# A change to a kernel

A Trainium2 kernel in raw Bass for eight cores. Each change is traced through the code before it is run; then its result is given, and at the end why.

## The inputs

From the reference program:

~~~python
D_MODEL = 2048
BATCH = 4
SEQ = 2048
DEPTH = 1
MEM_LEN = 256
HEAD_DIM = 128
POOL_WINDOWS = (2, 4, 8, 16)
POOL_WIDTH = D_MODEL // 4
POOL_GROUP = POOL_WIDTH // len(POOL_WINDOWS)
ATTN_WIDTH = D_MODEL - POOL_WIDTH
DILATED_PAIRS = ((128, 1), (512, 4), (2048, 16))
ATTN_HEADS = ATTN_WIDTH // HEAD_DIM
HEADS_PER_GROUP = ATTN_HEADS // len(DILATED_PAIRS)
ATTN_OUT_WIDTH = HEADS_PER_GROUP * HEAD_DIM
IN_PROJ_WIDTH = POOL_WIDTH + 3 * ATTN_WIDTH
MIX_OUT_WIDTH = POOL_WIDTH + ATTN_OUT_WIDTH
CROSS_HEADS = 4
CROSS_HEAD_DIM = D_MODEL // CROSS_HEADS
D_FF = 11 * D_MODEL // 4
ROPE_THETA = 10000.0
EPS = 1e-6
BAND_BLOCK = 64
NEG = -1e30
def setup_inputs(seed: int = 0) -> dict:
    key = jax.random.key(seed)
    ks = jax.random.split(key, 24)
    def w(k, shape, fan_in):
        return jax.random.normal(k, shape, jnp.float32) * (fan_in ** -0.5)
    def gain(k, shape):
        return 1.0 + 0.05 * jax.random.normal(k, shape, jnp.float32)
    x = jax.random.normal(ks[0], (BATCH, SEQ, D_MODEL), jnp.float32)
    mem = jax.random.normal(ks[1], (BATCH, MEM_LEN, D_MODEL), jnp.float32)
    offs = jax.random.randint(ks[2], (BATCH, 1), 0, 1024, dtype=jnp.int32)
    positions = (jnp.arange(SEQ, dtype=jnp.int32)[None, :] + offs).astype(jnp.int32)
    L = DEPTH
    return {
        "x": x,
        "mem": mem,
        "positions": positions,
        "ffn1_norm": gain(ks[3], (L, D_MODEL)),
        "ffn1_w_gate": w(ks[4], (L, D_MODEL, D_FF), D_MODEL),
        "ffn1_w_up": w(ks[5], (L, D_MODEL, D_FF), D_MODEL),
        "ffn1_w_down": w(ks[6], (L, D_FF, D_MODEL), D_FF),
        "mix_norm": gain(ks[7], (L, D_MODEL)),
        "w_in": w(ks[8], (L, D_MODEL, IN_PROJ_WIDTH), D_MODEL),
        "pool_w": w(ks[9], (L, len(POOL_WINDOWS), POOL_GROUP, POOL_GROUP), POOL_GROUP),
        "pool_scale": gain(ks[10], (L, POOL_WIDTH)),
        "w_out": w(ks[11], (L, MIX_OUT_WIDTH, D_MODEL), MIX_OUT_WIDTH),
        "cross_norm": gain(ks[12], (L, D_MODEL)),
        "mem_norm": gain(ks[13], (L, D_MODEL)),
        "w_cq": w(ks[14], (L, D_MODEL, D_MODEL), D_MODEL),
        "w_ck": w(ks[15], (L, D_MODEL, D_MODEL), D_MODEL),
        "w_cv": w(ks[16], (L, D_MODEL, D_MODEL), D_MODEL),
        "w_co": w(ks[17], (L, D_MODEL, D_MODEL), D_MODEL),
        "ffn2_norm": gain(ks[18], (L, D_MODEL)),
        "ffn2_w_gate": w(ks[19], (L, D_MODEL, D_FF), D_MODEL),
        "ffn2_w_up": w(ks[20], (L, D_MODEL, D_FF), D_MODEL),
        "ffn2_w_down": w(ks[21], (L, D_FF, D_MODEL), D_FF),
        "final_norm": gain(ks[22], (D_MODEL,)),
    }
~~~

## The kernel

This version passes the check below. Parts that the changes do not touch are left out, as marked.

~~~python
import numpy as np
import concourse.bass as bass
import concourse.mybir as mybir
from concourse.bass_utils import run_bass_kernel_spmd
F32 = mybir.dt.float32
BF16 = mybir.dt.bfloat16
I32 = mybir.dt.int32
AF = mybir.ActivationFunctionType
ALU = mybir.AluOpType
AX = mybir.AxisListType
D = 2048
NT = 1024
KC = 16
NF = 44
DFF = 5632
G = 11
# ... lines 17 to 31 left out
    def up(self, key, by=1):
        self.n += by
        self.table[key] = self.n
        return by
    def also(self, key):
        self.table[key] = self.n
    def at(self, key):
        return self.table.get(key, 1)
# ... lines 40 to 43 left out
    def wait_ge(self, count, value):
        if value > self.seen.get(count.name, 0):
            self.seen[count.name] = value
            self.e.wait_ge(count.h, value)
def ffn_order(gi):
    fs = list(range(gi * G, gi * G + G))
    if gi == 0:
        for hf in range(2):
# ... lines 52 to 55 left out
    for f in fs:
        for part in ('gate', 'up'):
            for hf in range(2):
                yield (part, f, hf)
def down_order(p, gi):
# ... lines 61 to 93 stand in the diff
    for t in range(tiles):
        steps.append(('score', j, g, t))
# ... lines 96 to 122 left out
    for part, f, hf in ffn_order(gi):
# ... lines 124 to 141 left out
        for hf in range(2):
            yield ('cw', oc, hf)
def program(nc, table):
    def din(name, shape, dt=F32):
        return nc.dram_tensor(name, list(shape), dt, kind="ExternalInput").ap()
    xT_own = din("xT_own", [D, NT])
    xT_oth = din("xT_oth", [D, NT])
    memT = din("memT", [D, 256])
    pos_own = din("pos_own", [128, NT], I32)
    pos_oth = din("pos_oth", [128, NT], I32)
    cst = din("cst", [128, 64])
# ... lines 153 to 159 stand in the diff
    w2gu = din("w2gu", [2 * NF, 128, KC * 128])
    w2d = din("w2d", [NG, KC, 128, G * 128])
# ... lines 162 to 169 left out
    outT = nc.dram_tensor("outT", [D, NT], F32, kind="ExternalOutput").ap()
    scr_k = nc.dram_tensor("scr_k", [12, 128, NT], BF16).ap()
    scr_a = nc.dram_tensor("scr_a", [2, 128, KC, 512], BF16).ap()
    scr_b = nc.dram_tensor("scr_b", [KC, 128, 8, 128], BF16).ap()
    scr_v = nc.dram_tensor("scr_v", [12, 128, 16, 128], BF16).ap()
    top = [SBUF0]
    def sb(name, shape, dt):
        size = {F32: 4, I32: 4, BF16: 2}[dt]
        for n in shape[1:]:
            size *= n
        at = top[0]
        top[0] = at + (size + 31) // 32 * 32
        assert top[0] <= 229344, name
        return nc.alloc_sbuf_tensor_at(name, list(shape), dt, offset=at)
    HB = sb("HB", [128, KC, NT], F32)
    XN = sb("XN", [128, KC, NT], BF16)
    WFM = [sb("wfm%d" % i, [128, KC, 128], BF16) for i in range(NWFM)]
    CST = sb("CST", [128, 64], F32)
# ... lines 188 to 199 stand in the diff
    COS2 = sb("COS2", [128, NT], F32)
    SIN2 = sb("SIN2", [128, NT], F32)
    shared = top[0]
    ACTB = [sb("actb%d" % i, [128, NT], BF16) for i in range(G)]
# ... lines 204 to 206 left out
    COS = sb("cos1", [128, NT], F32)
    SIN = sb("sin1", [128, NT], F32)
    angles_at = top[0]
    MN = sb("mn", [128, KC, 256], BF16)
    top[0] = made
    RSM = sb("rsm", [128, 256], F32)
    KVH = sb("kvh", [128, 4, 256], BF16)
# ... lines 214 to 220 left out
    OQF = [sb("qfo%d" % i, [128, 512], F32) for i in range(2)]
    OT1 = sb("t1o", [128, 512], F32)
    OT2 = sb("t2o", [128, 512], F32)
    KST = [sb("kst%d" % i, [128, NT], BF16) for i in range(2)]
    OVT = [sb("vts%d" % i, [128, NT], BF16) for i in range(2)]
    VST = [sb("vst%d" % i, [128, 16, 128], BF16) for i in range(2)]
    MF = [sb("mf%d" % i, [128, 4, 256], F32) for i in range(4)]
    SQM = [sb("sqm%d" % i, [128, 256], F32) for i in range(2)]
    ACM = sb("acm", [128, 256], F32)
# ... lines 230 to 233 left out
    QF = [sb("qfw%d" % i, [128, 512], F32) for i in range(2)]
    T1, T2 = SQG[0], SQG[1]
    QG = sb("qg", [128, 3, NT], BF16)
    KG = sb("kg", [128, 3, 2 * NT], BF16)
    VG = sb("vg", [128, 3, 16, 128], BF16)
# ... lines 239 to 245 left out
    UP = sb("up", [128, NT + 16], F32)
    A1 = sb("a1", [128, NT + 16], F32)
# ... lines 248 to 254 left out
    AQK = [sb("aqk%d" % i, [128, KC, 512], BF16) for i in range(2)]
    PX = [sb("px%d" % i, [128, 512], F32) for i in range(2)]
    PN = [sb("pn%d" % i, [128, 512], BF16) for i in range(2)]
# ... lines 258 to 261 left out
    PS = [nc.alloc_psum_tensor("ps%d" % i, [128, 512], F32) for i in range(8)]
    PSB = PS[7][:].bitcast(BF16)
    PSB3 = PSB.rearrange("p (t d) -> p t d", d=128)
    PSC3 = [PS[b][:].bitcast(BF16).rearrange("p (t d) -> p t d", d=128) for b in (6, 7)]
    pe_done = Count(nc, "pe_done", table)
    act_done = Count(nc, "act_done", table)
    dve_done = Count(nc, "dve_done", table)
    const_in = Count(nc, "const_in", table)
    x_in = [[Count(nc, "x_in%d_%d" % (c, hf), table) for hf in range(2)] for c in range(KC)]
    xo_in = [[Count(nc, "xo_in%d_%d" % (c, hf), table) for hf in range(2)] for c in range(KC // 2)]
# ... lines 272 to 274 left out
    mem_in = [Count(nc, "mem_in%d" % i, table) for i in range(4)]
# ... lines 276 to 280 left out
    ko_in = [Count(nc, "ko_in%d" % i, table) for i in range(3)]
    vo_in = [Count(nc, "vo_in%d" % i, table) for i in range(3)]
    k_out = [Count(nc, "k_out%d" % i, table) for i in range(2)]
    v_out = [Count(nc, "v_out%d" % i, table) for i in range(2)]
    out_out = Count(nc, "out_out", table)
    pe, act, dve, pool, sp = (Engine(e) for e in (nc.tensor, nc.scalar, nc.vector, nc.gpsimd, nc.sync))
    bank_of = table.setdefault('bank_of', {})
    emptied = table.setdefault('emptied', {})
    SCL = 128 ** -0.5
    SCC = 512 ** -0.5
    def hs(hf):
        return slice(hf * 512, (hf + 1) * 512)
    def tile_ap(buf2d, g, t):
        if g == 0:
            return buf2d[:, t * 128:(t + 1) * 128]
        if g == 1:
            r, lb = t // 2, t % 2
            return buf2d[:, 512 * lb + r:512 * lb + 512:4]
# ... lines 299 to 317 stand in the diff
            for t in range(8 if g < 2 else 2):
                att_index[j, g, t] = len(att_index)
    staged = {}
    for kind, hh, u in MEMORY:
        if kind in ('cq', 'co'):
            staged[kind, hh, u] = len(staged)
    norms = ['f1o', 'mixo', 'f1w', 'mixw', 'crs', 'f2', 'fin']
    RS = {name: RSS[i % 2] for i, name in enumerate(norms)}
    before = {name: norms[i - 1] for i, name in enumerate(norms) if i}
    gain_col = {'f1o': 0, 'mixo': 1, 'f1w': 0, 'mixw': 1, 'crs': 2, 'mem': 3, 'f2': 4, 'fin': 5}
    rope_keys = []
    for st in oth_order():
# ... lines 330 to 332 left out
    for st in mixer_order():
        if st[0] in 'qk':
            rope_keys.append(st)
    rope_index = {k: i for i, k in enumerate(rope_keys)}
# ... lines 337 to 344 stand in the diff
            before = tenant.get(b)
            tenant[b] = key
            bank_of[key] = b
            if before in emptied:
                which, value = emptied[before]
                pe.wait_ge(act_done if which == 'act' else dve_done, value)
            return PS[b]
        def next_bank(key, ring):
            b = rings[ring][turn[ring] % len(rings[ring])]
            turn[ring] += 1
            return open_bank(key, b)
        def weights():
            m = loads[0]
            loads[0] += 1
            s = m % NWFM
            pe.wait_ge(w_in[s], 16 * (m // NWFM + 1))
            return WFM[s]
        def used():
            pe_done.also(('wfm', loads[0] - 1))
# ... lines 364 to 374 left out
        def project(key, ring, wt, nk, rhs, w=512):
            ps = next_bank(key, ring)
            for k in range(nk):
                ins = nc.tensor.matmul(ps[:, 0:w], wt[:, k, :], rhs(k), start=k == 0, stop=k == nk - 1)
            ins.then_inc(pe_done.h, pe_done.up(key))
        def stat(name, hf, ring):
            ps = next_bank(('st', name, hf), ring)
            pe.wait_ge(dve_done, dve_done.at(('acc', name, hf)))
            nc.tensor.matmul(ps[:], ONF[:], ACC[:, hs(hf)], start=True, stop=True).then_inc(
                pe_done.h, pe_done.up(('st', name, hf)))
# ... lines 385 to 393 left out
        def memory(kind, hh, u):
# ... lines 395 to 407 left out
            else:
                flat = wt[:].rearrange("p k c -> p (k c)")
                for mt in range(2):
                    ps = next_bank((kind, hh, u, mt), 'F')
                    pe.wait_ge(dve_done, dve_done.at(('cv', hh, 3)))
                    for cc in range(4):
                        ins = nc.tensor.matmul(ps[:], KVH[:, cc, mt * 128:(mt + 1) * 128],
                                               flat[:, cc * 512:(cc + 1) * 512], start=cc == 0, stop=cc == 3)
# ... lines 416 to 429 stand in the diff
        def ffn(p, name):
# ... lines 431 to 467 left out
        def transposes(key, src, g, rows):
            open_bank(key, 7)
            for n, t in enumerate(rows):
                out = PSB[:, n * 128:(n + 1) * 128] if g < 2 else PSB[0:64, n * 128:(n + 1) * 128]
                ins = nc.tensor.transpose(out, tile_ap(src, g, t), IDB[:])
            ins.then_inc(pe_done.h, pe_done.up(key))
# ... lines 474 to 477 left out
        for st in oth_order():
            if st[0] in 'vk':
# ... lines 480 to 513 stand in the diff
            if st[0] in 'qkv':
                kind, j, g, hf = st
                if hf == 0:
                    wt = weights()
# ... lines 518 to 581 left out
        for st in cross_order():
# ... lines 583 to 612 left out
        for hf in range(2):
            stat('fin', hf, 'F')
    def scalar_program():
# ... lines 616 to 630 left out
        def gained(name, c, hf):
            col = gain_col[name] * KC + c
            nc.scalar.activation(out=XN[:, c, hs(hf)], in_=HB[:, c, hs(hf)], func=AF.Copy,
                                 scale=GN[:, col:col + 1]).then_inc(act_done.h, act_done.up(('xn', name, hf, c)))
# ... lines 635 to 686 left out
        ffn(0, 'f1o', 'mixo')
# ... lines 688 to 708 stand in the diff
            elif st[0] == 'k':
                hd, hf = st[1:]
                i = rope_index['ko', hd, hf]
# ... lines 712 to 722 stand in the diff
                sq('f1w', hf * KC + c, c, hf)
        end('oth')
        begin('oth')
# ... lines 726 to 731 stand in the diff
        emptied['st', 'mem', 0] = ('act', act_done.n)
        ffn(1, 'f1w', 'mixw')
        for hf in range(2):
            root('mixw', hf)
        for st in mixer_order():
            if st[0] in 'qk':
                kind, j, g, hf = st
# ... lines 739 to 747 left out
            elif st[0] == 'vt':
# ... lines 749 to 751 left out
                for rb in range(1 if g < 2 else 2):
                    act.wait_ge(pe_done, pe_done.at(('vt', j, g, rb)))
                    rows = slice(0, 128) if g < 2 else slice(0, 64)
                    nc.scalar.copy(out=VG[rows, g, rb * 8:(rb + 1) * 8, :], in_=PSB3[rows]).then_inc(
                        act_done.h, act_done.up(('vtc', j, g)))
                    emptied['vt', j, g, rb] = ('act', act_done.n)
# ... lines 758 to 764 stand in the diff
                nc.scalar.activation(out=PEX[i % 2][:, 0:w], in_=PS[bank_of[st]][:, 0:w], func=AF.Exp,
# ... lines 766 to 794 left out
        for st in cross_order():
# ... lines 796 to 823 left out
        for hf in range(2):
            root('fin', hf)
    def vector_program():
        V = nc.vector
        def own():
            dve.wait_ge(dve_done, dve_done.n)
# ... lines 830 to 834 left out
        def gained(name, c, hf):
            col = gain_col[name] * KC + c
            V.tensor_scalar(out=XN[:, c, hs(hf)], in0=HB[:, c, hs(hf)], scalar1=GN[:, col:col + 1], scalar2=None,
                            op0=ALU.mult).then_inc(dve_done.h, dve_done.up(('xn', name, hf, c)))
# ... lines 839 to 913 left out
        def angles():
            for n in range(4):
                tag, sl = 'ow'[n // 2], hs(n % 2)
                S, C = ((SIN, COS), (SIN2, COS2))[n // 2]
# ... lines 918 to 961 left out
        def scale_tables(name, S, C):
            for T in (C, S):
# ... lines 964 to 977 stand in the diff
            dve.wait_ge(act_done, act_done.at(('px', i)))
# ... lines 979 to 999 left out
        ffn(0, 'f1o', 'mixo')
# ... lines 1001 to 1050 stand in the diff
        ffn(1, 'f1w', 'mixw')
        inverse('mixw')
# ... lines 1053 to 1055 left out
        for st in mixer_order():
            if st[0] == 'v':
# ... lines 1058 to 1061 left out
                V.tensor_tensor(out=VTS[:, hs(hf)], in0=PS[bank_of[st]][:], in1=RS['mixw'][:, hs(hf)],
                                op=ALU.mult).then_inc(dve_done.h, dve_done.up(st))
                emptied[st] = ('dve', dve_done.n)
            elif st[0] == 'swap':
                kind, j, g, hf = st[1:]
                i = rope_index[st[1:]] % 2
                if j:
# ... lines 1069 to 1075 stand in the diff
                keys, vals, mcol, qw = score_tile(g, t)
                w = len(keys) * qw
# ... lines 1078 to 1109 left out
            elif st[0] == 'merge':
# ... lines 1111 to 1114 left out
                V.tensor_tensor(out=CCA[:, j, :], in0=NUM[:], in1=DEN[:], op=ALU.mult).then_inc(
# ... lines 1116 to 1118 left out
        W_ = NT + 16
        for g in range(4):
# ... lines 1121 to 1136 stand in the diff
                V.tensor_tensor(out=B4[:, 2:W_ - 1], in0=A1[:, 1:W_ - 2], in1=A1[:, 3:W_], op=ALU.add).then_inc(
                    dve_done.h, dve_done.up('sum4'))
                cur = B4
                own()
            if g >= 2:
                V.tensor_tensor(out=A1[:, 4:W_ - 3], in0=B4[:, 2:W_ - 5], in1=B4[:, 6:W_ - 1], op=ALU.add).then_inc(
                    dve_done.h, dve_done.up('sum8'))
                cur = A1
                own()
            if g >= 3:
                V.tensor_tensor(out=B4[:, 8:W_ - 7], in0=A1[:, 4:W_ - 11], in1=A1[:, 12:W_ - 3], op=ALU.add).then_inc(
# ... lines 1148 to 1157 stand in the diff
                dve_done.h, dve_done.up(('pl', g)))
        order = down_order(1, 0)
        for n, (oc, hf) in enumerate(order):
            dve.wait_ge(pe_done, pe_done.at(('wo', oc, hf)))
            V.tensor_tensor(out=HB[:, oc, hs(hf)], in0=PS[bank_of['wo', oc, hf]][:], in1=HB[:, oc, hs(hf)],
                            op=ALU.add).then_inc(dve_done.h, dve_done.up(('h', 'wo', oc, hf)))
# ... lines 1164 to 1171 left out
        V.reciprocal(out=RSC[:], in_=RSC[:]).then_inc(dve_done.h, dve_done.up('rsc'))
        own()
        V.tensor_scalar(out=RSC[:], in0=RSC[:], scalar1=SCC, scalar2=None, op0=ALU.mult).then_inc(
            dve_done.h, dve_done.up('rsc'))
        order = f2_order
        n = 0
        for st in cross_order():
# ... lines 1179 to 1205 left out
        for hf in range(2):
# ... lines 1207 to 1215 left out
    def weights_program():
        loads = [0]
        downs = [0]
        def load(src, nk):
            m = loads[0]
            loads[0] += 1
            s = m % NWFM
            if m >= NWFM:
                pool.wait_ge(pe_done, pe_done.at(('wfm', m - NWFM)))
            elif m:
                c, hf = ((3, 0), (5, 0), (7, 0), (3, 1))[m - 1]
                pool.wait_ge(xo_in[c][hf], 16)
            nc.gpsimd.dma_start(out=WFM[s][:, 0:nk, :], in_=src.rearrange("p (k c) -> p k c", c=128)[:, 0:nk, :]).then_inc(
                w_in[s].h, w_in[s].up(m, 16))
        def load_down(Wd, gi, oc):
            m = downs[0]
            downs[0] += 1
# ... lines 1233 to 1237 left out
        def ffn(p, Wgu, Wd, stage):
            for gi in range(NG):
                order = [oc for oc, hf in down_order(p, gi) if hf == 0 or (p == 2 and gi == NG - 1)]
                seen = []
                for part, f, hf in ffn_steps(p, gi):
# ... lines 1243 to 1260 left out
                    if p == 0 and gi == 0 and len(seen) == 20:
                        nc.gpsimd.dma_start(out=MSK[:], in_=masks).then_inc(mask_in.h, mask_in.up(0, 16))
                        nc.gpsimd.dma_start(out=IDB[:], in_=ident_in).then_inc(mask_in.h, mask_in.up(1, 16))
                for oc in order[NWD:]:
                    load_down(Wd, gi, oc)
        ffn(0, w1gu, w1d, None)
# ... lines 1267 to 1273 stand in the diff
            if st[0] in 'qkv' and st[3] == 0:
                load(win2[(st[1] * 3 + st[2]) * 3 + 'qkv'.index(st[0])], KC)
# ... lines 1276 to 1285 left out
        for st in cross_order():
# ... lines 1287 to 1293 left out
    def moves_program():
# ... lines 1295 to 1297 left out
        for hf in range(2):
# ... lines 1299 to 1301 left out
        for n, (dst, src) in enumerate([(CST, cst), (EDGE, edge), (PSC, pscale)]):
# ... lines 1303 to 1309 left out
        for n, (c, hf) in enumerate(down_order(0, NG - 1)):
# ... lines 1311 to 1315 left out
        sp.wait_ge(act_done, act_done.at(('end', ('ffn', 0))))
        sp.wait_ge(dve_done, dve_done.at(('end', ('ffn', 0))))
        for i in range(4):
            nc.sync.dma_start(out=MF[i][:], in_=memT.rearrange("(c p) t -> p c t", p=128)[:, 4 * i:4 * i + 4, :]).then_inc(
                mem_in[i].h, mem_in[i].up('mem', 16))
# ... lines 1321 to 1338 stand in the diff
        for (kind, hh, u), i in staged.items():
            sp.wait_ge(act_done, act_done.at(('staged', i)))
# ... lines 1341 to 1350 left out
        sp.wait_ge(act_done, act_done.at(('end', ('ffn', 1))))
        sp.wait_ge(dve_done, dve_done.at(('end', ('ffn', 1))))
        for st in mixer_order():
            if st[0] == 'k' and st[3] == 1:
                kind, j, g, hf = st
# ... lines 1356 to 1369 stand in the diff
                        vo_in[g].h, vo_in[g].up(j, 16))
        for i in range(2):
            sp.wait_ge(st_out[i], st_out[i].at(30 + i))
        sp.wait_ge(pe_done, pe_done.at(('pw', 3, 1)))
        for hp in range(2):
            nc.sync.dma_start(out=AQK[hp][:], in_=scr_a[hp]).then_inc(a_in[hp].h, a_in[hp].up('a', 16))
        ov = outT.rearrange("(c p) t -> p c t", p=128)
        for hf in range(2):
# ... lines 1378 to 1395 left out
def _fm(W, nk):
    K, C = W.shape
# ... lines 1398 to 1400 left out
def kernel(x, mem, positions, ffn1_norm, ffn1_w_gate, ffn1_w_up, ffn1_w_down, mix_norm, w_in, pool_w, pool_scale,
# ... lines 1402 to 1405 left out
    mem = np.asarray(mem, f32)
    positions = np.asarray(positions, np.int32)
# ... lines 1408 to 1410 left out
        return np.ascontiguousarray(np.stack([a, b], axis=1).reshape(2 * NF, 128, KC * 128))
# ... lines 1412 to 1420 left out
    for hd in range(12):
# ... lines 1422 to 1441 left out
    gains = np.ascontiguousarray(np.concatenate(
        [pc(ffn1_norm[0]), pc(mix_norm[0]), pc(cross_norm[0]), pc(mem_norm[0]), pc(ffn2_norm[0]), pc(final_norm)],
        axis=1))
    pscale = np.ascontiguousarray(np.asarray(pool_scale, f32)[0].reshape(4, 128).T)
    ident = np.eye(128, dtype=f32)
    ii = np.arange(128)[:, None]
    jj = np.arange(128)[None, :]
# ... lines 1449 to 1495 stand in the diff
            "poolw": poolw, "wout": woutf, "wcqt": wcqt, "wck": wckf, "wcv": wcvf, "wcom": wcom,
# ... lines 1497 to 1500 left out
    res = run_bass_kernel_spmd(nc, in_maps, core_ids=list(range(8)))
# ... lines 1502 to 1506 stand in the diff
~~~

## The check

Each version is built for the chip and then run in the instruction-level simulator with its race detector on. The run must end, and the outputs must be finite and agree with the reference within bounds. A version can fail by a data race, a semaphore race, a deadlock, NaN or inf, wrong values, a read of memory that it has not written, or a refusal by the build. The simulator fills memory that was never written with NaN and refuses most reads of bytes that still belong to an earlier tile.

## Change 1, to the kernel above

~~~diff
--- before.py
+++ after.py
@@ -61,33 +61,43 @@
     if p == 2 and gi == NG - 1:
         return [(oc, hf) for hf in range(2) for oc in range(KC)]
     return [(oc, hf) for oc in range(KC) for hf in range(2)]
+OTH_WIDTH = {0: 128, 1: 512, 2: NT}
+OTH_HEADS = [4 * g + j for j in range(4) for g in (2, 0, 1)]
+def oth_pieces(hd):
+    w = OTH_WIDTH[hd // 4]
+    return [(hf, min(w, 512)) for hf in range((w + 511) // 512)]
 def oth_order():
-    late, stats = [], []
-    for hd in range(12):
-        for hf in range(2):
-            yield ('v', hd, hf)
-            yield from late[:1]
-            late = late[1:]
-            yield from stats[:1]
-            stats = stats[1:]
-        late.append(('vt', hd))
-        if hd == 5:
-            stats = [('stat', c, hf) for hf in range(2) for c in range(KC)]
-        if hd == 6:
-            yield ('tables',)
-    for hd in range(12):
-        for hf in range(2):
-            yield ('k', hd, hf)
-            yield from late[:2]
-            late = late[2:]
-            yield from stats[:1]
-            stats = stats[1:]
-            late.append(('swap', hd, hf))
-    yield from late
+    late = []
+    stats = [('stat', c, hf) for hf in range(2) for c in range(KC)]
+    mems = [('mem', c) for c in range(KC)]
+    age = 0
+    for kind in 'vk':
+        for n, hd in enumerate(OTH_HEADS):
+            for hf, w in oth_pieces(hd):
+                yield (kind, hd, hf)
+                age += 1
+                while late and late[0][0] + 2 <= age:
+                    yield late.pop(0)[1]
+                if kind == 'k':
+                    late.append((age, ('swap', hd, hf)))
+                    many = 1 + (n % 3 == 0)
+                else:
+                    many = n >= 6
+                    for _ in range(2 if n >= 3 else 0):
+                        if mems:
+                            yield mems.pop(0)
+                for _ in range(many):
+                    if stats:
+                        yield stats.pop(0)
+            if kind == 'v':
+                late.append((age, ('vt', hd)))
+                if n % 3 == 1:
+                    yield ('halo', n // 3)
+            elif n == 1:
+                yield ('memstat',)
+    for _, st in late:
+        yield st
     yield from stats
-    for g in range(4):
-        for hf in range(2):
-            yield ('halo', g, hf)
 def att_steps(j, g):
     tiles = 8 if g < 2 else 2
     steps = []
@@ -153,7 +163,7 @@
     edge = din("edge", [128, 64])
     gains = din("gains", [128, 6 * KC])
     pscale = din("pscale", [128, 4])
-    masks = din("masks", [128, 1664])
+    masks = din("masks", [128, 896])
     ident_in = din("ident", [128, 128])
     w1gu = din("w1gu", [2 * NF, 128, KC * 128])
     w1d = din("w1d", [NG, KC, 128, G * 128])
@@ -188,12 +198,12 @@
     EDGE = sb("EDGE", [128, 64], F32)
     GN = sb("GN", [128, 6 * KC], F32)
     PSC = sb("PSC", [128, 4], F32)
-    MSK = sb("MSK", [128, 1664], BF16)
+    MSK = sb("MSK", [128, 896], BF16)
     IDB = sb("IDB", [128, 128], BF16)
     ONF = sb("ONF", [128, 128], F32)
     ONB = sb("ONB", [128, 128], BF16)
     EPSB = sb("EPSB", [128, 1], F32)
-    UPH = sb("UPH", [128, 4, 16], F32)
+    UPH = sb("UPH", [128, 4, 8], F32)
     SQG = [sb("sqg%d" % i, [128, 512], F32) for i in range(3)]
     RSS = [sb("RS%d" % i, [128, NT], F32) for i in range(2)]
     ACC = sb("ACC", [128, NT], F32)
@@ -299,19 +309,19 @@
         return buf2d[:, t:NT:16]
     def score_tile(g, t):
         if g == 0:
-            kts = [(t - 1) % 16, t, t + 1]
+            kts = [kt for kt in (t - 1, t, t + 1) if kt >= 0]
             keys = [KG[:, g, kt * 128:(kt + 1) * 128] for kt in kts]
-            vals = [VG[:, g, kt if kt < 8 else (8 if kt == 8 else 15), :] for kt in kts]
-            return keys, vals, 384 if t == 0 else (768 if t == 7 else 0), 128
+            vals = [VG[:, g, kt, :] for kt in kts]
+            return keys, vals, 0 if t else 128, 128
         if g == 1:
             r, lb = t // 2, t % 2
-            lts = [(lb - 1) % 4, lb, lb + 1]
+            lts = [0, 1, 2] if lb else [0, 1]
             keys = [KG[:, g, 512 * lt + r:512 * lt + 512:4] for lt in lts]
-            vals = [VG[:, g, (r * 2 + lt) if lt < 2 else (8 + r * 2 + (lt - 2)), :] for lt in lts]
-            return keys, vals, 384 if lb == 0 else 768, 128
+            vals = [VG[:, g, (r * 2 + lt) if lt < 2 else 8 + r, :] for lt in lts]
+            return keys, vals, 0 if lb else 128, 128
         keys = [KG[:, g, (t * 8 + r8):2 * NT:16] for r8 in range(8)]
         vals = [VG[:, g, t * 8 + r8, :] for r8 in range(8)]
-        return keys, vals, 1152, 64
+        return keys, vals, 384, 64
     att_index = {}
     for j in range(4):
         for g in range(3):
@@ -337,8 +347,8 @@
     f2_order = [st[1:] for st in cross_order() if st[0] == 'cw']
     def tensor_program():
         tenant = {}
-        turn = {'A': 0, 'B': 0, 'C': 0, 'M': 0, 'F': 0, 'X': 0, 'T': 0}
-        rings = {'A': [0, 1, 6], 'B': [2, 3], 'C': [4, 5], 'M': [6], 'F': list(range(8)), 'X': list(range(6)), 'T': [6, 7]}
+        turn = {'A': 0, 'B': 0, 'C': 0, 'F': 0, 'O': 0, 'X': 0, 'T': 0}
+        rings = {'A': [0, 1, 6], 'B': [2, 3], 'C': [4, 5], 'F': list(range(8)), 'O': list(range(7)), 'X': list(range(6)), 'T': [6, 7]}
         loads = [0]
         downs = [0]
         def open_bank(key, b):
@@ -416,14 +426,15 @@
                     ins.then_inc(pe_done.h, pe_done.up((kind, hh, u, mt)))
             used()
             pe_done.also(('used', kind, hh, u))
-        def project_x(key, ring, wt, name, hf):
+        def project_x(key, ring, wt, name, hf, w=512):
             ps = next_bank(key, ring)
             for k in range(KC):
-                if name == 'f2':
+                if name == 'f2' or (name == 'f1w' and k % 2):
                     pe.wait_ge(act_done, act_done.at(('xn', name, hf, k)))
                 else:
                     pe.wait_ge(dve_done, dve_done.at(('xn', name, hf, k)))
-                ins = nc.tensor.matmul(ps[:], wt[:, k, :], XN[:, k, hs(hf)], start=k == 0, stop=k == KC - 1)
+                ins = nc.tensor.matmul(ps[:, 0:w], wt[:, k, :], XN[:, k, hf * 512:hf * 512 + w], start=k == 0,
+                                       stop=k == KC - 1)
             ins.then_inc(pe_done.h, pe_done.up(key))
         def end(stage):
             pe_done.also(('end', stage))
@@ -480,34 +491,35 @@
                 kind, hd, hf = st
                 if hf == 0:
                     wt = weights()
-                project_x(('o' + kind, hd, hf), 'B' if kind == 'v' else 'A', wt, 'mixo', hf)
-                if hf == 1:
+                project_x(('o' + kind, hd, hf), 'O', wt, 'mixo', hf, min(OTH_WIDTH[hd // 4], 512))
+                if hf == oth_pieces(hd)[-1][0]:
                     used()
-                if st == ('v', 0, 1):
-                    stat('mixo', 0, 'C')
-                    stat('mixo', 1, 'C')
+                if st == ('v', OTH_HEADS[0], 0):
+                    stat('mixo', 0, 'O')
+                    stat('mixo', 1, 'O')
+            elif st[0] == 'memstat':
+                ps = next_bank(('st', 'mem', 0), 'O')
+                pe.wait_ge(dve_done, dve_done.at(('acm', KC - 1)))
+                nc.tensor.matmul(ps[:, 0:256], ONF[:], ACM[:], start=True, stop=True).then_inc(
+                    pe_done.h, pe_done.up(('st', 'mem', 0)))
             elif st[0] == 'vt':
                 hd = st[1]
-                if hd == 8:
-                    ps = next_bank(('st', 'mem', 0), 'C')
-                    pe.wait_ge(dve_done, dve_done.at(('acm', KC - 1)))
-                    nc.tensor.matmul(ps[:, 0:256], ONF[:], ACM[:], start=True, stop=True).then_inc(
-                        pe_done.h, pe_done.up(('st', 'mem', 0)))
-                pe.wait_ge(dve_done, dve_done.at(('ov', hd, 1)))
-                if hd < 8:
-                    transposes(('ovt', hd, 0), OVT[hd % 2][:], hd // 4, range(8))
+                g, i = hd // 4, OTH_HEADS.index(hd) % 2
+                pe.wait_ge(dve_done, dve_done.at(('ov', hd, oth_pieces(hd)[-1][0])))
+                if g < 2:
+                    open_bank(('ovt', hd, 0), 7)
+                    for r in range(4 if g else 1):
+                        src = OVT[i][:, r:512:4] if g else OVT[i][:, 0:128]
+                        ins = nc.tensor.transpose(PSB[:, r * 128:(r + 1) * 128], src, IDB[:])
+                    ins.then_inc(pe_done.h, pe_done.up(('ovt', hd, 0)))
                 else:
-                    transposes(('ovt', hd, 0), OVT[hd % 2][:], 2, range(8))
-                    transposes(('ovt', hd, 1), OVT[hd % 2][:], 2, range(8, 16))
+                    transposes(('ovt', hd, 0), OVT[i][:], 2, range(8))
+                    transposes(('ovt', hd, 1), OVT[i][:], 2, range(8, 16))
                 pe_done.also(('ovtdone', hd))
             elif st[0] == 'halo':
-                g, hf = st[1:]
-                if hf == 0:
-                    wt = weights()
-                at = slice(1016, 1024) if hf == 0 else slice(0, 8)
-                project(('halo', g, hf), 'A', wt, KC, lambda k: XN[:, k, at], 8)
-                if hf == 1:
-                    used()
+                wt = weights()
+                project(('halo', st[1]), 'O', wt, KC, lambda k: XN[:, k, 0:8], 8)
+                used()
         end('oth')
         ffn(1, 'f1w')
         for st in mixer_order():
@@ -688,21 +700,17 @@
         act.wait_ge(const_in, const_in.at('all'))
         for hf in range(2):
             root('mixo', hf)
-        for c in range(KC):
-            act.wait_ge(mem_in[c // 4], 16)
-            if c >= 3:
-                act.wait_ge(dve_done, dve_done.at(('acm', c - 2)))
-            nc.scalar.activation(out=SQM[c % 2][:] if c else ACM[:], in_=MF[c // 4][:, c % 4, :],
-                                 func=AF.Square).then_inc(act_done.h, act_done.up(('sqm', c)))
         for st in oth_order():
             if st[0] == 'vt':
                 hd = st[1]
-                if hd >= 2:
-                    act.wait_ge(v_out[hd % 2], 16 * (hd // 2))
-                for rb in range(1 if hd < 8 else 2):
+                g, n = hd // 4, OTH_HEADS.index(hd)
+                if n >= 2:
+                    act.wait_ge(v_out[n % 2], 16 * (n // 2))
+                rows = slice(0, 128) if g < 2 else slice(0, 64)
+                for rb in range(2 if g == 2 else 1):
+                    w = (1, 4, 8)[g]
                     act.wait_ge(pe_done, pe_done.at(('ovt', hd, rb)))
-                    rows = slice(0, 128) if hd < 8 else slice(0, 64)
-                    nc.scalar.copy(out=VST[hd % 2][rows, rb * 8:(rb + 1) * 8, :], in_=PSB3[rows]).then_inc(
+                    nc.scalar.copy(out=VST[n % 2][rows, rb * 8:rb * 8 + w, :], in_=PSB3[rows, 0:w, :]).then_inc(
                         act_done.h, act_done.up(('vst', hd, rb)))
                     emptied['ovt', hd, rb] = ('act', act_done.n)
                 act_done.also(('vst', hd))
@@ -712,11 +720,18 @@
                 if i >= 2:
                     act.wait_ge(dve_done, dve_done.at(('orope',) + rope_keys[i - 2][1:]))
                 act.wait_ge(pe_done, pe_done.at(('ok', hd, hf)))
-                ps = PS[bank_of['ok', hd, hf]]
-                nc.scalar.copy(out=OQF[i % 2][64:128, :], in_=ps[0:64, :]).then_inc(
+                ps, w = PS[bank_of['ok', hd, hf]], min(OTH_WIDTH[hd // 4], 512)
+                nc.scalar.copy(out=OQF[i % 2][64:128, 0:w], in_=ps[0:64, 0:w]).then_inc(
                     act_done.h, act_done.up(('oqf', hd, hf)))
-                nc.scalar.copy(out=OQF[i % 2][0:64, :], in_=ps[64:128, :]).then_inc(
+                nc.scalar.copy(out=OQF[i % 2][0:64, 0:w], in_=ps[64:128, 0:w]).then_inc(
                     act_done.h, act_done.up(('oqf', hd, hf)))
+            elif st[0] == 'mem':
+                c = st[1]
+                act.wait_ge(mem_in[c // 4], 16)
+                if c >= 3:
+                    act.wait_ge(dve_done, dve_done.at(('acm', c - 2)))
+                nc.scalar.activation(out=SQM[c % 2][:] if c else ACM[:], in_=MF[c // 4][:, c % 4, :],
+                                     func=AF.Square).then_inc(act_done.h, act_done.up(('sqm', c)))
             elif st[0] == 'stat':
                 c, hf = st[1:]
                 act.wait_ge(x_in[c][hf], 16)
@@ -726,6 +741,9 @@
         for i in range(2):
             act.wait_ge(k_out[i], 96)
             act.wait_ge(v_out[i], 96)
+        for hf in range(2):
+            for c in range(1, KC, 2):
+                gained('f1w', c, hf)
         act.wait_ge(pe_done, pe_done.at(('st', 'mem', 0)))
         nc.scalar.activation(out=RSM[:], in_=PS[bank_of['st', 'mem', 0]][:, 0:256], func=AF.Sqrt, bias=EPSB[:],
                              scale=1.0 / D).then_inc(act_done.h, act_done.up('rootm'))
@@ -758,7 +776,8 @@
             elif st[0] == 'score':
                 j, g, t = st[1:]
                 i = att_index[j, g, t]
-                w = 384 if g < 2 else 512
+                keys, vals, mcol, qw = score_tile(g, t)
+                w = len(keys) * qw
                 if i >= 2:
                     act.wait_ge(dve_done, dve_done.at(('ptn', i - 2)))
                 act.wait_ge(pe_done, pe_done.at(st))
@@ -964,14 +983,14 @@
                 for hf in range(2):
                     V.tensor_tensor(out=T[:, hs(hf)], in0=T[:, hs(hf)], in1=RS[name][:, hs(hf)], op=ALU.mult).then_inc(
                         dve_done.h, dve_done.up(('scaled', name)))
-        def rotate(key, swapped, cos, sin, t1, t2, out, done):
+        def rotate(key, swapped, cos, sin, t1, t2, out, done, w=512):
             own()
-            V.tensor_tensor(out=t1[:], in0=PS[bank_of[key]][:], in1=cos, op=ALU.mult).then_inc(
+            V.tensor_tensor(out=t1, in0=PS[bank_of[key]][:, 0:w], in1=cos, op=ALU.mult).then_inc(
                 dve_done.h, dve_done.up('t1'))
             emptied[key] = ('dve', dve_done.n)
-            V.tensor_tensor(out=t2[:], in0=swapped, in1=sin, op=ALU.mult).then_inc(dve_done.h, dve_done.up('t2'))
+            V.tensor_tensor(out=t2, in0=swapped, in1=sin, op=ALU.mult).then_inc(dve_done.h, dve_done.up('t2'))
             own()
-            V.tensor_tensor(out=out, in0=t1[:], in1=t2[:], op=ALU.add).then_inc(dve_done.h, dve_done.up(done))
+            V.tensor_tensor(out=out, in0=t1, in1=t2, op=ALU.add).then_inc(dve_done.h, dve_done.up(done))
         def normalise(i):
             if i >= 2:
                 dve.wait_ge(pe_done, pe_done.at(('ct', i - 2)))
@@ -1001,50 +1020,53 @@
         inverse('mixo')
         own()
         scale_tables('mixo', SIN, COS)
-        for c in range(KC):
-            dve.wait_ge(mem_in[c // 4], 16)
-            col = gain_col['mem'] * KC + c
-            V.tensor_scalar(out=MN[:, c, :], in0=MF[c // 4][:, c % 4, :], scalar1=GN[:, col:col + 1], scalar2=None,
-                            op0=ALU.mult).then_inc(dve_done.h, dve_done.up(('mn', c)))
-            if c:
-                dve.wait_ge(act_done, act_done.at(('sqm', c)))
-                own()
-                V.tensor_tensor(out=ACM[:], in0=SQM[c % 2][:], in1=ACM[:], op=ALU.add).then_inc(
-                    dve_done.h, dve_done.up(('acm', c)))
         own()
         for st in oth_order():
             if st[0] == 'v':
                 hd, hf = st[1:]
-                if hd >= 2:
-                    dve.wait_ge(pe_done, pe_done.at(('ovtdone', hd - 2)))
+                n, w = OTH_HEADS.index(hd), min(OTH_WIDTH[hd // 4], 512)
+                if n >= 2:
+                    dve.wait_ge(pe_done, pe_done.at(('ovtdone', OTH_HEADS[n - 2])))
                 key = ('ov', hd, hf)
                 dve.wait_ge(pe_done, pe_done.at(key))
-                V.tensor_tensor(out=OVT[hd % 2][:, hs(hf)], in0=PS[bank_of[key]][:], in1=RS['mixo'][:, hs(hf)],
-                                op=ALU.mult).then_inc(dve_done.h, dve_done.up(key))
+                V.tensor_tensor(out=OVT[n % 2][:, hf * 512:hf * 512 + w], in0=PS[bank_of[key]][:, 0:w],
+                                in1=RS['mixo'][:, hf * 512:hf * 512 + w], op=ALU.mult).then_inc(
+                    dve_done.h, dve_done.up(key))
                 emptied[key] = ('dve', dve_done.n)
+            elif st[0] == 'mem':
+                c = st[1]
+                dve.wait_ge(mem_in[c // 4], 16)
+                col = gain_col['mem'] * KC + c
+                V.tensor_scalar(out=MN[:, c, :], in0=MF[c // 4][:, c % 4, :], scalar1=GN[:, col:col + 1], scalar2=None,
+                                op0=ALU.mult).then_inc(dve_done.h, dve_done.up(('mn', c)))
+                if c:
+                    dve.wait_ge(act_done, act_done.at(('sqm', c)))
+                    own()
+                    V.tensor_tensor(out=ACM[:], in0=SQM[c % 2][:], in1=ACM[:], op=ALU.add).then_inc(
+                        dve_done.h, dve_done.up(('acm', c)))
             elif st[0] == 'stat':
                 c, hf = st[1:]
                 add_square('f1w', hf * KC + c, c, hf)
             elif st[0] == 'swap':
                 hd, hf = st[1:]
+                n, w = OTH_HEADS.index(hd), min(OTH_WIDTH[hd // 4], 512)
                 i = rope_index['ko', hd, hf] % 2
-                if hd >= 2:
-                    dve.wait_ge(k_out[hd % 2], 16 * (hd // 2))
+                if n >= 2:
+                    dve.wait_ge(k_out[n % 2], 16 * (n // 2))
                 dve.wait_ge(act_done, act_done.at(('oqf', hd, hf)))
-                rotate(('ok', hd, hf), OQF[i][:], COS[:, hs(hf)], SIN[:, hs(hf)], OT1, OT2,
-                       KST[hd % 2][:, hs(hf)], ('orope', hd, hf))
+                part = slice(hf * 512, hf * 512 + w)
+                rotate(('ok', hd, hf), OQF[i][:, 0:w], COS[:, part], SIN[:, part], OT1[:, 0:w], OT2[:, 0:w],
+                       KST[n % 2][:, part], ('orope', hd, hf), w)
             elif st[0] == 'halo':
-                g, hf = st[1:]
-                dve.wait_ge(pe_done, pe_done.at(('halo', g, hf)))
-                at = slice(1016, 1024) if hf == 0 else slice(0, 8)
-                V.scalar_tensor_tensor(out=UPH[:, g, hf * 8:(hf + 1) * 8], in0=PS[bank_of['halo', g, hf]][:, 0:8],
-                                       scalar=CST[:, 2 + hf:3 + hf], in1=RS['mixo'][:, at], op0=ALU.mult,
-                                       op1=ALU.mult).then_inc(dve_done.h, dve_done.up(('halo', g, hf)))
-                emptied['halo', g, hf] = ('dve', dve_done.n)
+                key = ('halo', st[1])
+                dve.wait_ge(pe_done, pe_done.at(key))
+                V.tensor_tensor(out=UPH[:, st[1], :], in0=PS[bank_of[key]][:, 0:8], in1=RS['mixo'][:, 0:8],
+                                op=ALU.mult).then_inc(dve_done.h, dve_done.up(key))
+                emptied[key] = ('dve', dve_done.n)
         end('oth')
         begin('oth')
         for hf in range(2):
-            for c in range(KC):
+            for c in range(0, KC, 2):
                 gained('f1w', c, hf)
         dve.wait_ge(act_done, act_done.at('rootm'))
         V.reciprocal(out=RSM[:], in_=RSM[:]).then_inc(dve_done.h, dve_done.up('rsm'))
@@ -1069,7 +1091,7 @@
                     dve.wait_ge(pe_done, pe_done.at(('score', j - 1, g, 7 if g < 2 else 1)))
                 dve.wait_ge(act_done, act_done.at(('qf',) + st[1:]))
                 out = QG[:, g, hs(hf)] if kind == 'q' else KG[:, g, hs(hf)]
-                rotate(st[1:], QF[i][:], COS2[:, hs(hf)], SIN2[:, hs(hf)], T1, T2, out, ('rope',) + st[1:])
+                rotate(st[1:], QF[i][:], COS2[:, hs(hf)], SIN2[:, hs(hf)], T1[:], T2[:], out, ('rope',) + st[1:])
             elif st[0] == 'score':
                 j, g, t = st[1:]
                 i = att_index[j, g, t]
@@ -1121,16 +1143,20 @@
             if g:
                 dve.wait_ge(pe_done, pe_done.at(('pw', g - 1, 1)))
             own()
-            V.tensor_copy(out=UP[:, 0:8], in_=UPH[:, g, 0:8]).then_inc(dve_done.h, dve_done.up('halo0'))
-            V.tensor_copy(out=UP[:, NT + 8:NT + 16], in_=UPH[:, g, 8:16]).then_inc(dve_done.h, dve_done.up('halo1'))
+            if g == 0:
+                V.memset(UP[:, 0:8], 0.0).then_inc(dve_done.h, dve_done.up('halo0'))
+            V.tensor_copy(out=UP[:, NT + 8:NT + 16], in_=UPH[:, g, :]).then_inc(dve_done.h, dve_done.up('halo1'))
             for hf in range(2):
                 dve.wait_ge(pe_done, pe_done.at(('u', g, hf)))
                 V.tensor_tensor(out=UP[:, 8 + hf * 512:8 + (hf + 1) * 512], in0=PS[bank_of['u', g, hf]][:],
                                 in1=RS['mixw'][:, hs(hf)], op=ALU.mult).then_inc(dve_done.h, dve_done.up(('up', g, hf)))
                 emptied['u', g, hf] = ('dve', dve_done.n)
             own()
-            V.tensor_tensor(out=A1[:, 1:W_], in0=UP[:, 1:W_], in1=UP[:, 0:W_ - 1], op=ALU.add).then_inc(
-                dve_done.h, dve_done.up('sum2'))
+            V.scalar_tensor_tensor(out=A1[:, 1:W_], in0=UP[:, 0:W_ - 1], scalar=CST[:, 2:3], in1=UP[:, 1:W_],
+                                   op0=ALU.mult, op1=ALU.add).then_inc(dve_done.h, dve_done.up('sum2'))
+            own()
+            V.scalar_tensor_tensor(out=A1[:, 1:W_ - 1], in0=UP[:, 2:W_], scalar=CST[:, 3:4], in1=A1[:, 1:W_ - 1],
+                                   op0=ALU.mult, op1=ALU.add).then_inc(dve_done.h, dve_done.up('sum2'))
             cur = A1
             own()
             if g >= 1:
@@ -1148,10 +1174,8 @@
                     dve_done.h, dve_done.up('sum16'))
                 cur = B4
                 own()
-            V.tensor_tensor(out=cur[:, 8:16], in0=cur[:, 8:16], in1=EDGE[:, g * 16:g * 16 + 8], op=ALU.mult).then_inc(
+            V.tensor_tensor(out=cur[:, 8:16], in0=cur[:, 8:16], in1=EDGE[:, g * 8:g * 8 + 8], op=ALU.mult).then_inc(
                 dve_done.h, dve_done.up('edge0'))
-            V.tensor_tensor(out=cur[:, NT:NT + 8], in0=cur[:, NT:NT + 8], in1=EDGE[:, g * 16 + 8:g * 16 + 16],
-                            op=ALU.mult).then_inc(dve_done.h, dve_done.up('edge1'))
             own()
             V.scalar_tensor_tensor(out=PL[:], in0=cur[:, 8:NT + 8], scalar=1.0 / (2, 4, 8, 16)[g],
                                    in1=UP[:, 8:NT + 8], op0=ALU.mult, op1=ALU.subtract).then_inc(
@@ -1267,7 +1291,7 @@
         for st in oth_order():
             if st[0] in 'vk' and st[2] == 0:
                 load(win1[2 * st[1] + (1 if st[0] == 'v' else 0)], KC)
-            elif st[0] == 'halo' and st[2] == 0:
+            elif st[0] == 'halo':
                 load(win1[24 + st[1]], KC)
         ffn(1, w1gu, w1d, 'oth')
         for st in mixer_order():
@@ -1321,18 +1345,17 @@
         for st in oth_order():
             if st[0] == 'vt':
                 hd = st[1]
+                g, n = hd // 4, OTH_HEADS.index(hd)
+                rows, w = (slice(0, 128), (1, 4)[g]) if g < 2 else (slice(0, 64), 16)
                 sp.wait_ge(act_done, act_done.at(('vst', hd)))
-                if hd < 8:
-                    nc.sync.dma_start(out=scr_v[hd][:, 0:8, :], in_=VST[hd % 2][:, 0:8, :]).then_inc(
-                        v_out[hd % 2].h, v_out[hd % 2].up(hd, 16))
-                else:
-                    nc.sync.dma_start(out=scr_v[hd][0:64], in_=VST[hd % 2][0:64]).then_inc(
-                        v_out[hd % 2].h, v_out[hd % 2].up(hd, 16))
-            elif st[0] == 'swap' and st[2] == 1:
+                nc.sync.dma_start(out=scr_v[hd][rows, 0:w, :], in_=VST[n % 2][rows, 0:w, :]).then_inc(
+                    v_out[n % 2].h, v_out[n % 2].up(hd, 16))
+            elif st[0] == 'swap' and st[2] == oth_pieces(st[1])[-1][0]:
                 hd = st[1]
-                sp.wait_ge(dve_done, dve_done.at(('orope', hd, 1)))
-                nc.sync.dma_start(out=scr_k[hd], in_=KST[hd % 2][:]).then_inc(
-                    k_out[hd % 2].h, k_out[hd % 2].up(hd, 16))
+                n, w = OTH_HEADS.index(hd), OTH_WIDTH[hd // 4]
+                sp.wait_ge(dve_done, dve_done.at(('orope', hd, st[2])))
+                nc.sync.dma_start(out=scr_k[hd][:, 0:w], in_=KST[n % 2][:, 0:w]).then_inc(
+                    k_out[n % 2].h, k_out[n % 2].up(hd, 16))
         for i in range(2):
             sp.wait_ge(k_out[i], 96)
             sp.wait_ge(v_out[i], 96)
@@ -1356,14 +1379,16 @@
                 hd = 4 * g + j
                 if j:
                     sp.wait_ge(pe_done, pe_done.at(('score', j - 1, g, 7 if g < 2 else 1)))
-                nc.sync.dma_start(out=KG[:, g, NT:2 * NT], in_=scr_k[hd]).then_inc(ko_in[g].h, ko_in[g].up(j, 16))
+                w = OTH_WIDTH[g]
+                nc.sync.dma_start(out=KG[:, g, NT:NT + w], in_=scr_k[hd][:, 0:w]).then_inc(ko_in[g].h, ko_in[g].up(j, 16))
             elif st[0] == 'vt':
                 j, g = st[1:]
                 hd = 4 * g + j
                 if j:
                     sp.wait_ge(pe_done, pe_done.at(('den', j - 1, g, 7 if g < 2 else 1)))
                 if g < 2:
-                    nc.sync.dma_start(out=VG[:, g, 8:16, :], in_=scr_v[hd][:, 0:8, :]).then_inc(
+                    w = (1, 4)[g]
+                    nc.sync.dma_start(out=VG[:, g, 8:8 + w, :], in_=scr_v[hd][:, 0:w, :]).then_inc(
                         vo_in[g].h, vo_in[g].up(j, 16))
                 else:
                     nc.sync.dma_start(out=VG[64:128, g, :, :], in_=scr_v[hd][0:64]).then_inc(
@@ -1449,47 +1474,34 @@
     m_prev = (ii >= jj + 64).astype(f32)
     m_own = (np.abs(ii - jj) <= 64).astype(f32)
     m_next = (ii <= jj - 64).astype(f32)
-    z = np.zeros((128, 128), f32)
-    li, ei = ii // 2, ii % 2
-    lj, ej = jj // 2, jj % 2
-    same = (ei == ej)
+    l2i = np.arange(128)[:, None]
+    l2j = np.arange(64)[None, :]
+    m2 = np.tile(((l2i < 64) | ((l2i - 64) <= l2j)).astype(f32), (1, 8))
+    masks = np.ascontiguousarray(np.concatenate([m_prev, m_own, m_next, m2], axis=1))
     invf = (10000.0 ** (-(np.arange(64, dtype=f32)) / 64.0)).astype(f32)
     in_maps = []
     for c in range(8):
         b, half = c // 2, c % 2
-        own = slice(half * NT, (half + 1) * NT)
-        oth = slice((1 - half) * NT, (2 - half) * NT)
+        step = 1 if half == 0 else -1
+        xs, ps = x[b][::step], positions[b][::step]
         cst = np.zeros((128, 64), f32)
         cst[:, 0] = np.concatenate([invf, invf])
         cst[:64, 1] = -1.0
         cst[64:, 1] = 1.0
-        cst[:, 2] = 1.0 if half == 1 else 0.0
-        cst[:, 3] = 1.0 if half == 0 else 0.0
+        cst[:, 2] = 1.0 if half == 0 else 0.0
+        cst[:, 3] = 1.0 if half == 1 else 0.0
         edge = np.ones((128, 64), f32)
         for gi, w in enumerate((2, 4, 8, 16)):
-            t = np.arange(NT) + half * NT
+            t = np.arange(2048)[::step][0:8]
             lo = np.clip(t - w // 2, 0, 2048)
             hi = np.clip(t + w - w // 2, 0, 2048)
-            corr = (w / (hi - lo)).astype(f32)
-            edge[:, gi * 16:gi * 16 + 8] = corr[None, 0:8]
-            edge[:, gi * 16 + 8:gi * 16 + 16] = corr[None, NT - 8:NT]
-        m01 = np.concatenate([m_prev, m_own, m_next], axis=1)
-        m01_first = np.concatenate([m_prev if half == 1 else z, m_own, m_next], axis=1)
-        m01_last = np.concatenate([m_prev, m_own, m_next if half == 0 else z], axis=1)
-        l2i = np.arange(128)[:, None]
-        l2j = np.arange(64)[None, :]
-        if half == 0:
-            m2s = ((l2i < 64) | ((l2i - 64) <= l2j)).astype(f32)
-        else:
-            m2s = ((l2i < 64) | ((l2i - 64) >= l2j)).astype(f32)
-        m2 = np.tile(m2s, (1, 8))
-        masks = np.ascontiguousarray(np.concatenate([m01, m01_first, m01_last, m2], axis=1))
+            edge[:, gi * 8:gi * 8 + 8] = (w / (hi - lo)).astype(f32)[None, :]
         in_maps.append({
-            "xT_own": np.ascontiguousarray(x[b, own, :].T),
-            "xT_oth": np.ascontiguousarray(x[b, oth, :].T),
+            "xT_own": np.ascontiguousarray(xs[:NT].T),
+            "xT_oth": np.ascontiguousarray(xs[NT:].T),
             "memT": np.ascontiguousarray(mem[b].T),
-            "pos_own": np.ascontiguousarray(np.broadcast_to(positions[b, own][None, :], (128, NT))),
-            "pos_oth": np.ascontiguousarray(np.broadcast_to(positions[b, oth][None, :], (128, NT))),
+            "pos_own": np.ascontiguousarray(np.broadcast_to(ps[None, :NT], (128, NT))),
+            "pos_oth": np.ascontiguousarray(np.broadcast_to(ps[None, NT:], (128, NT))),
             "cst": cst, "edge": edge, "gains": gains, "pscale": pscale, "masks": masks,
             "ident": ident,
             "w1gu": w1gu, "w1d": w1d, "w2gu": w2gu, "w2d": w2d, "win1": win1, "win2": win2,
@@ -1502,5 +1514,5 @@
     out = np.empty((4, 2048, D), f32)
     for c in range(8):
         b, half = c // 2, c % 2
-        out[b, half * NT:(half + 1) * NT, :] = res.results[c]["outT"].T
+        out[b, half * NT:(half + 1) * NT, :] = res.results[c]["outT"].T[::1 - 2 * half]
     return out
~~~

### Trace

1. Hunks in order.
- `oth_order` rewritten: `OTH_HEADS`, `oth_pieces`, new steps `mem`, `memstat`, one-argument `halo`; `tables` dropped.
- `masks`/`MSK` 1664 to 896 columns; `UPH` 16 to 8.
- `score_tile`: two or three key tiles, new mask columns.
- Rings: `M` out, `'O': list(range(7))` in.
- `project_x`: width `w`, odd `f1w` chunks wait on `act_done`.
- PE oth loop: every projection, stat, memstat and halo on ring `O`; transposes on bank 7.
- Scalar: VST widths, OQF widths, `mem` squares moved into the loop, odd `f1w` gains added before `rootm`; score width from the keys.
- Vector: `rotate` width, `mem` in the loop, OVT/KST indexed by n, one halo, even gains; pool sums with CST scalars, EDGE stride 8.
- Pool and SP: halo loads, narrow scr_v/scr_k stores, narrow KG/VG loads.
- Host: masks, reversed sequence for half 1, edge, cst, output reversal.

2. Step order by hand. `OTH_HEADS` = 8,0,4, 9,1,5, 10,2,6, 11,3,7. Heads 8 to 11 have two pieces, the others one, so each kind has 16 pieces. mems: n=3 gives 4, n=4 and 5 give 2 each, n=6 gives 4, n=7 and 8 give 2 each: 16. stats: v gives 8 (n=6..11), k gives 4 at each of n=0,3,6,9 and 1 at each of the other eight: 24, total 32. Nothing is dropped, and `memstat` at k n=1 follows all mems.

3. Do PE and Pool agree on weight slots? Pool loads on `st[0] in 'vk' and st[2] == 0` and on every `halo`; PE calls `weights()` on hf 0 and on every halo. `'vt' in 'vk'` is false. No other `weights()` falls between hf 0 and hf 1 of a head, so `used()` marks the right load. Closed.

4. OVT/VST/KST slots. Index n%2; the vector engine waits `('ovtdone', OTH_HEADS[n - 2])`, scalar waits `v_out[n % 2], 16 * (n // 2)`, vector waits `k_out[n % 2], 16 * (n // 2)`. For n=2 that is 16, the n=0 store; for n=11 it is 80, five stores on parity 1. The parities hold six stores each, giving the 96 waited for at the end. Closed.

5. Transposed widths. g=0 writes one 128-column block, g=1 four, and scalar copies `PSB3[rows, 0:w, :]` with w 1 or 4; only written PSUM is read. The SP store and the VG reload use the same w; `score_tile` reads VG 8 at most for g=0 and 8+r, r up to 3, for g=1. KG reads end at NT+128 and NT+512, as loaded. Closed.

6. Odd gains on scalar. The new `gained('f1w', c, hf)` writes XN through `act_done`, and `project_x` waits `act_done` for odd k, `dve_done` for even. HB was waited for on scalar by `x_in` in each of the 32 `stat` steps. The bodies of `begin` and of tensor-side `ffn` are left out. On the printed lines, the keys match.

7. Masks. 896 = 3*128 + 512. g=0 at t=0 takes column 0 after dropping the previous tile: which mask is column 0? `m_prev`, while the keys are t and t+1, needing `m_own` first. The printed `0 if t else 128` gives 128 at t=0, so own and next; at t=7 column 0 covers three tiles. Correct. g=1 likewise. Reversal turns the last-half mask into the first-half one; the bands are symmetric.

8. Pool sums. sum2 = UP[i-1]*c2 + UP[i] and then + UP[i+1]*c3. For half 0, c2=1, c3=0: the former sum. For half 1 reversed, UP[i]+UP[i+1] is the mirrored window. UP's left 8 columns are set to 0 once at g=0 and never written again; the right 8 come from UPH. A1's last column lacks the third term, but sum4 writes B4 2..W_-2, reading A1 up to W_-1; for half 1 that column feeds B4[W_-2], and the g=3 chain's final 8..NT+8 reads A1[:, 12:W_-3] built from B4 up to W_-2. Does a bad B4[W_-2] reach the used range? sum8 at i reads B4[i+2]; sum16 at i reads sum8[i+4]; i = NT+7 reaches B4[NT+13], and W_-2 is NT+14. Not reached.

9. Ring `O` reuse. `open_bank` waits for the previous tenant's `emptied` entry. ('ov'), ('halo') entries come from the vector engine in the same loop. ('ok') is set at `t1`, which follows the `oqf` wait, so scalar's bank reads are covered. The one left is `('st', 'mem', 0)`: when is it emptied?

10. Count `O` allocations before it: v 16, mixo stats 2, halos 4, k n=0 two, k n=1 one: 25, indices 0..24. `memstat` is index 25, bank 25 % 7 = 4. Then k n=2 (head 4) is 26, n=3 (head 9) 27 and 28, n=4 (head 1) 29, n=5 (head 5) 30, n=6 (head 10) 31 and 32. Index 32 % 7 = 4, so `('ok', 10, 1)` takes the bank holding the memory statistic, with more heads still to go.

11. Who empties it? Scalar's `emptied['st', 'mem', 0] = ('act', act_done.n)` stands after `rootm`, and ahead of `rootm` in scalar's own program are `end('oth')`, `begin('oth')`, `act.wait_ge(k_out[i], 96)` and `act.wait_ge(v_out[i], 96)`. The value PE waits for therefore counts an activation issued only once both k_out counts reach 96.

12. Can k_out reach 96 first? It needs all twelve scr_k stores. Head 10's store waits `('orope', 10, 1)`, whose `rotate` reads bank of `('ok', 10, 1)`, whose matmuls sit behind the PE wait. At that point at most heads 8,0,4,9,1,5 can be stored: three per parity, 48. So PE waits on act_done, scalar waits on k_out, SP waits on dve_done, the vector engine waits on PE.

13. Does the wait really get emitted? `emptied` lives in `table`, as `bank_of` and the Count tables do, and the `at` lookups of later-traced engines require an earlier pass that filled them; the key is present with the rootm value, above any act_done value PE has seen. The old ring C = [4,5] had only the two mixo stats and this one in oth, so its bank was never retaken before scalar passed `begin('oth')`.

14. Weighing. The other changes close on their printed lines. The cycle of steps 10 to 12 depends on no schedule: every core should stop in the k projections, before any output is written. The forecast is a deadlock.

Verdict before the run: it deadlocks (chance of passing: 3 in 100).

### Result

The version deadlocked.

~~~text
DeadlockException: Deadlock detected!
simulate(): machine quiescent with 5 timeline(s) still parked — deadlock:
  Core 0: ACT waits for PE, PE waits for ACT.
  Core 0: ACT is stuck at I-19962 (EventSemaphore, just before kernel.py:724): pe_done (Sem100) is 384 and must be >= 385. PE I-5497 (Matmult, kernel.py:436) would add 1, but comes 16 instructions after I-5481, where PE is stuck; 1136 more instructions would add to it.
  Core 0: PE is stuck at I-5481 (EventSemaphore, just before kernel.py:436): act_done (Sem101) is 232 and must be >= 273. ACT I-19963 (TensorCopy, kernel.py:724) would add 1, but comes 1 instruction after I-19962, where ACT is stuck; 753 more instructions would add to it.
  Core 0: SP is stuck at I-27754 (EventSemaphore, just before kernel.py:1357): dve_done (Sem102) is 705 and must be >= 714. DVE I-23001 (TensorTensor, kernel.py:862) would add 1, but comes 2 instructions after I-22999, where DVE is stuck; 1603 more instructions would add to it.
  Core 0: DVE is stuck at I-22999 (EventSemaphore, just before kernel.py:862): act_done (Sem101) is 232 and must be >= 235. ACT I-19963 (TensorCopy, kernel.py:724) would add 1, but comes 1 instruction after I-19962, where ACT is stuck; 753 more instructions would add to it.
  Core 0: PL is stuck at I-26743 (EventSemaphore, just before kernel.py:1252): pe_done (Sem100) is 384 and must be >= 385. PE I-5497 (Matmult, kernel.py:436) would add 1, but comes 16 instructions after I-5481, where PE is stuck; 1136 more instructions would add to it.
~~~

## Trying a fix

Steps 10 to 12 found it: PE at I-5481 wants act_done 273, the `rootm` count, with act_done at 232, while ACT at I-19962 wants pe_done 385, the last matmul of `('ok', 10, 1)`. Ring `O` must never retake the statistic's bank; reserving bank 6 leaves `rootm` where it stands.

~~~diff
--- before.py
+++ after.py
@@ -349,5 +349,5 @@
         tenant = {}
         turn = {'A': 0, 'B': 0, 'C': 0, 'F': 0, 'O': 0, 'X': 0, 'T': 0}
-        rings = {'A': [0, 1, 6], 'B': [2, 3], 'C': [4, 5], 'F': list(range(8)), 'O': list(range(7)), 'X': list(range(6)), 'T': [6, 7]}
+        rings = {'A': [0, 1, 6], 'B': [2, 3], 'C': [4, 5], 'F': list(range(8)), 'O': list(range(6)), 'X': list(range(6)), 'T': [6, 7]}
         loads = [0]
         downs = [0]
@@ -499,5 +499,5 @@
                     stat('mixo', 1, 'O')
             elif st[0] == 'memstat':
-                ps = next_bank(('st', 'mem', 0), 'O')
+                ps = open_bank(('st', 'mem', 0), 6)
                 pe.wait_ge(dve_done, dve_done.at(('acm', KC - 1)))
                 nc.tensor.matmul(ps[:, 0:256], ONF[:], ACM[:], start=True, stop=True).then_inc(
~~~

Inside the oth loop bank 6 now has one tenant, and projections rotate over banks 0 to 5, whose readers all run in that loop. A later retake of bank 6 waits for `rootm`, which needs only oth work already issued by PE. Six banks exceed the two-piece delay of `swap`. No storage is added. The left-out bodies of `begin` and `ffn`, and values never reached before, keep the risk of a hidden second fault. Chance of passing: 80 in 100.

The patched version passed the check.

The patched version passed in the simulator and was not run on a chip. It cures the fault: no projection in the loop takes the statistic's bank any more, while `rootm` keeps its place. Ring `O` gives up one of its seven banks.

"must never retake" is too strong: freeing the bank inside the loop, by a `rootm` in the `memstat` step, could also serve if the storage of `RSM` is free there, which left-out lines decide; it is untried. "whose readers all run in that loop" is false: `root('mixo', hf)` runs before it. The forecast left `begin` and `ffn` open.

## Why change 1 failed

The rule is that of in-order streams: a PSUM bank may be retaken only if the engine that frees it can reach the freeing instruction without the instruction that retakes it. Here `rootm` stands after scalar's whole loop, so no projection that follows `memstat` in that loop may need its bank.

Before the change the statistic used ring C, which no v, k or halo in the loop used; they had B and A.

A chip would hang as well: the Trainium skill's hang page lists an unsatisfiable set of waits as a cause (not run).

The trace in hindsight. The forecast was right. Steps 10 and 11 decided it, and they hold: the counted allocations and the `emptied` mark behind `rootm`.

Step 12 is false in two links. "scalar waits on k_out": it never gets there, and is stuck before the copy of `('ok', 10, 1)`. "the vector engine waits on PE": it waits for scalar, for the square of the next `stat`. The cycle is PE and ACT alone; its three stores per parity, 48, do hold.

Step 7 first says that g=0 at t=0 takes column 0. That is false: the value there is 128, as the step itself then quotes.

Step 9's "The one left" is not exact: the two mixo statistics, which step 10 counts, are also on ring `O`. Scalar calls `root('mixo', hf)` for them before its loop, and the patched version passed with them on that ring, so they close no cycle.

The first result answers the question of step 13: the wait is emitted, and PE is stuck at it.

To carry over. When a change moves a PSUM result onto a shared bank ring, count allocations until its bank comes round again, and check that the engine freeing it can reach that line without the projection that wants the bank.
